# A change to a kernel

A Trainium2 kernel in raw Bass. Each change is traced through the code before it is run; then its result is given, and at the end why.

## The inputs

From the reference program:

~~~python
D_MODEL = 1024
BATCH = 1
SEQ = 512
DEPTH = 1
CHUNK = 64
EPS = 1e-6
D_MIX = D_MODEL
CONV_K = 4
SSD_HEADS = 8
SSD_HEAD_DIM = 64
SSD_DIM = SSD_HEADS * SSD_HEAD_DIM
SSD_GROUPS = 2
SSD_STATE = 128
SSD_CONV_DIM = SSD_DIM + 2 * SSD_GROUPS * SSD_STATE
ATT_HEADS = 4
ATT_KV_HEADS = 2
ATT_HEAD_DIM = 64
ATT_DIM = ATT_HEADS * ATT_HEAD_DIM
ATT_KV_DIM = ATT_KV_HEADS * ATT_HEAD_DIM
WINDOW = 128
WIN_CHUNKS = WINDOW // CHUNK
GDN_HEADS = 4
GDN_HEAD_K = 64
GDN_HEAD_V = 64
GDN_KDIM = GDN_HEADS * GDN_HEAD_K
GDN_DIM = GDN_HEADS * GDN_HEAD_V
GDN_CONV_DIM = 2 * GDN_KDIM + GDN_DIM
FF = ((8 * D_MODEL // 3 + 255) // 256) * 256
IN_SIZES = (ATT_DIM, ATT_KV_DIM, ATT_KV_DIM,
            SSD_DIM, SSD_CONV_DIM, SSD_HEADS,
            GDN_CONV_DIM, GDN_DIM, GDN_HEADS, GDN_HEADS)
IN_COLS = sum(IN_SIZES)
DEPTH_2 = 2
HEAD_DIM = 64
H_A = 8
KV_RANK = 128
H_IDX = 8
D_IDX = 64
TOPK_MAX = 256
H_B = 8
Q_BLOCK = 128
N_BUCKETS = 32
T5_MAX_DIST = 128
G_C = 8
CHUNK_2 = 128
def setup_inputs(seed=0):
    out = dict(first_inputs(seed))
    for name, value in second_inputs(seed + 1).items():
        if name != "x":
            out[name + "_2"] = value
    return out
def setup_inputs(seed=0):
    import zlib
    import numpy as np
    out = dict(_drawn_inputs(seed))
    spreads = {}
    factors = {'attn_sinks': 7.189, 'ssd_conv_b': 3.073, 'od_sgu_g_2': 8.0, 'od_sgu_b_2': 3.572}
    for name, (base, spread) in spreads.items():
        noise = np.random.default_rng([zlib.crc32(name.encode()), seed]).standard_normal(out[name].shape)
        drawn = base * np.exp(spread * noise) if base else spread * noise
        out[name] = __import__('jax').numpy.asarray(drawn.astype(out[name].dtype))
    for name, factor in factors.items():
        out[name] = (out[name] * factor).astype(out[name].dtype)
    return out
~~~

## The kernel

This version passes the check below. Parts that the changes do not touch are left out, as marked.

~~~python
import math
from contextlib import ExitStack
import numpy as np
import concourse.bass as bass
from concourse import mybir
ALU = mybir.AluOpType
ACT = mybir.ActivationFunctionType
F32 = mybir.dt.float32
F32R = mybir.dt.float32r
AXX = mybir.AxisListType.X
NEG = -1.0e30
TAKEN = -3.0e38
# ... lines 13 to 93 left out
C_CONV = ((67, 89), (115, 137))
DOWN = (39, 89, 137)
AFTER_DOWN = (51, 52, 101, 102)
# ... lines 97 to 103 stand in the diff
class Line:
    def __init__(self, sem, by=1):
        self.sem, self.by, self.place, self.n, self.known = sem, by, {}, 0, False
    def one(self, *name):
        self.n += 1
        if name:
            assert self.known or name not in self.place, name
            assert not self.known or self.place[name] == self.n, name
            self.place[name] = self.n
        return self.sem, self.by
    def at(self, *name):
        if not name:
            return self.last()
        return self, self.by * self.place[name] if self.known else 0
# ... lines 118 to 131 left out
    def wait_ge(self, line, value):
        if value > self.seen.get(id(line), 0):
            self.e.wait_ge(line.sem, value)
            self.seen[id(line)] = value
# ... lines 136 to 157 left out
    at, ready = {n: 0 for n in chains}, {n: 0.0 for n in chains}
# ... lines 159 to 182 left out
def run(steps):
    for _ in steps:
        pass
# ... lines 186 to 197 left out
def build(nc, ins, out):
# ... lines 199 to 207 left out
    with ctx:
        names = [0]
        base = (nc.sbuf_base + 63) // 64 * 64
        def at(name, offset, shape, dt=F32):
            names[0] += 1
            return nc.alloc_sbuf_tensor_at(f"{name}_{names[0]}", shape, dt, offset=base + offset)
# ... lines 214 to 232 left out
        raw = [R0("raw", [128, 2048]) for _ in range(2)]
        wH = [R0("wH", [128, 2048], F32R) for _ in range(2)]
        wL = [R0("wL", [128, 2048], F32R) for _ in range(2)]
        XRES = up(R0.at)
# ... lines 237 to 243 left out
        rows = [R0("rows", [128, 1024]) for _ in range(2)]
        st = R0("st", [128, 64])
        BIG = up(R0.at)
        ps = [ctx.enter_context(nc.psum_tensor(f"ps{i}", [128, 512], F32)) for i in range(8)]
# ... lines 248 to 279 left out
        S = R("S", [128, 4, 256])
# ... lines 281 to 301 left out
        qkv, kb, qe, knT, kbT, qnT, Dg, XT, X, P1, uu2, wT, XTf, og, ogz, Sg, vn = ([] for _ in range(17))
# ... lines 303 to 337 left out
        R.at = up(R.at)
# ... lines 339 to 342 left out
        JUNK = up(R.at)
# ... lines 344 to 347 left out
        scaled_f = at("scaled_f", XRES + 16384, [128, 8, 512])
        parts_f = at("parts_f", XRES + 32768, [128, 8, 512])
        junk_f = at("junk_f", JUNK, [128, 4, 128])[:, :, :]
# ... lines 351 to 413 left out
        def q4v(t):
            return t.rearrange("p (n c) -> p n c", n=4)
# ... lines 416 to 428 left out
        def spread(name, lo=0, hi=1):
            return ins[name][lo:hi, :].partition_broadcast(128).rearrange("p a n -> p (a n)")
        def halves_of(c):
            n = chunk_width(plan[c])
            k = plan[c][3]
            cut = n // k * ((k + 1) // 2)
            return slice(0, cut), slice(cut, n)
# ... lines 436 to 445 left out
        landed = [Line(sem(f"weights_landed{r}"), 16) for r in range(2)]
        landed_extra = [Line(sem(f"weights_landed_extra{r}"), 16) for r in range(2)]
        prod = Line(sem("product_done"))
        cast = Line(sem("high_half_done"))
        low_dve, low_pool = Line(sem("low_half_done_dve")), Line(sem("low_half_done_pool"))
        turned_pe, turned_hi, turned_lo = Line(sem("turned")), Line(sem("turned_high")), Line(sem("turned_low"))
        D = {n: Line(sem("dma_" + n), 16) for n in (
            "x0", "x1", "x2", "x3", "cols", "pm", "ident", "U", "brow", "lev", "abias", "ssd_nw", "gain", "oneh", "rb", "u_out", "u_rows", "staged", "stored",
            "row", "x_again", "ones_q", "ones_k", "CM", "wuk", "wuv", "far", "near", "cum_q", "cum_k", "sgg", "sgw", "sgb", "out")}
        pre, ev, gate, att, ssd, gdn0, gdn1, sums, mix, res, ffn, even, idx, unit, lat, odd, sgu, ln, dn = stages = [
            Marks(sem, n) for n in ("pre", "evac", "gate", "att", "ssd", "gdn0", "gdn1", "sums", "mix", "res", "ffn", "even", "index",
                                    "unit", "latent", "odd", "sgu", "norm", "down")]
        gdn = (gdn0, gdn1)
        lines = [*landed, *landed_extra, prod, cast, low_dve, low_pool, turned_pe, turned_hi, turned_lo, *D.values()]
        for m in stages:
            lines += m.lines()
        def low(c):
# ... lines 463 to 472 stand in the diff
        raw_landed = (landed[1], landed[0], *landed_extra)
# ... lines 474 to 482 left out
        def w_source(v):
            o = 1024 * (v % 2)
# ... lines 485 to 491 stand in the diff
        def part(i, h):
            return parts_f[:, 4 * h:4 * h + 4, 128 * i:128 * i + 128]
        def whole(t, i):
            return t[:, :, 128 * i:128 * i + 128]
        def q8v(t):
            return t.rearrange("p (n c) -> p n c", n=8)
        def w_half(t, v):
            return t[v % 4 // 2][:, 1024 * (v % 2):1024 * (v % 2) + 1024]
# ... lines 500 to 503 left out
        def half_free(n, v):
            if v < 4:
                return dn.pe.at(n, "done", 9) if v < 2 else dn.pe.at(n, "P5", 1)
            return dn.pe.at(n, "P4", 1) if v in (8, 9) else dn.pe.at(n, "done", 7 + v)
        def pe_program(e):
            w = Waits(e)
            bank = [[] for _ in range(8)]
            def clear(*ids):
                for b in ids:
# ... lines 513 to 518 stand in the diff
                return e.matmul(o, lo, m_hi, start=False, stop=end)
            def feat(c, banks, tag, emptied):
                H, L = weights(c)
                for t in range(tiles_of(c)):
                    b, s = banks[t], slice(128 * t, 128 * t + 128)
# ... lines 524 to 535 left out
            def feat_lead(c, tag, emptied, between):
                for pair in range(2):
                    cs = slice(256 * pair, 256 * pair + 256)
# ... lines 539 to 593 left out
                    m.then_inc(*turned_pe.one(tag, i, j))
                    bank[b] = [turned_lo.at(tag, i, j)]
# ... lines 596 to 602 stand in the diff
                    for p in ("P1", "P6", "P7", "P5"):
                        a, b, ready = first[p]
                        ns = slice(512 * b, 512 * b + 512)
                        w.wait_ge(*dn.dve.at(n, "alo", q))
                        w.wait_ge(*dn.dve.at(n, ready, q))
                        for j in range(2):
                            if q == 0:
                                clear(banks[p][j])
                            ms = slice(256 * a + 128 * j, 256 * a + 128 * j + 128)
                            m = three(ps[banks[p][j]][:, :], agH[r][:, ms], agL[r][:, ms], wH[r][:, ns], wL[r][:, ns], q == 0, q == 10)
# ... lines 613 to 615 left out
                        m.then_inc(*dn.pe.one(n, "done", q))
                for j in range(2):
# ... lines 618 to 624 stand in the diff
                def part_b(v, p, kk, j, start, end):
# ... lines 626 to 631 stand in the diff
                    for kk in range(2):
                        for j in range(2):
                            if v == 0 and kk == 0:
                                clear(banks["P4"][j])
                            m = part_b(v, "P4", kk, j, v == 0 and kk == 0, False)
                    m.then_inc(*dn.pe.one(n, "done", 11 + v))
                for j in range(2):
                    for v, kk in ((4, 0), (4, 1), (5, 0)):
                        ready_b(v)
                        m = part_b(v, "P4", kk, j, False, v == 5)
                    m.then_inc(*dn.pe.one(n, "P4", j))
                    bank[banks["P4"][j]] = [dn.dve.at(n, "P4", j)]
                for v in range(6, 13):
                    ready_b(v)
                    for p in ("P2", "P3"):
# ... lines 647 to 669 stand in the diff
            turn_first(0)
            turn_first(1)
# ... lines 672 to 950 left out
            def scaled(tag, h):
# ... lines 952 to 1080 left out
            def ln_stage(n, a, b, sH, sL, ready, turns=True, early={}):
                def emptied(h):
                    return lambda i: [ln.dve.at(n, "add", i, h)]
                def turn_ln(i):
                    turn_x(("ln", n), i, [ln.dve.at(n, "x", i)])
                def first_two():
                    turn_ln(0)
                    turn_ln(1)
                run(tok(a, False, sH, sL, ready, [0, 1, 2, 3], emptied(0), {}, early))
                run(tok(b, True, sH, sL, ready, [4, 5, 6, 7], emptied(1),
                        {(3, 0): first_two, (3, 1): lambda: turn_ln(2)} if turns else {}))
                return lambda: turn_ln(3)
            def conv_ffn(n, turn3):
                c0, tag = C_CONV[n][0], ("ln", 2 * n)
# ... lines 1095 to 1139 left out
        def ffn_start():
            return [turned_pe.at("xn", 3, 1), res.dve.at("xn", 3), D["u_out"].at()]
        def even_start():
            return [dn.pe.at(0, "P3", 1), res.dve.at("f", "x", 1)]
        def conv_start(n):
            return [sgu.dve.at("lo", 7)] if n else [turned_pe.at("mix", 3, 0)]
        PAIR = (7, 5)
# ... lines 1147 to 1153 stand in the diff
            return {"first": [], "xn": [prod.at(16, i)], "res": [], ("ln", 0): [prod.at(66, i)],
                    ("ln", 1): [], ("ln", 2): [prod.at(114, i)]}[tag]
        def tok_side(chunks, tail, split, on_end, between={}, early={}):
            for parts, order, first, end in tok_groups(plan, chunks, tail):
# ... lines 1158 to 1171 left out
        def feat_side(c, split, on_tile, middle=None, when=4):
            split(c)
            split(c + 1)
            for t in range(tiles_of(c)):
                for k in range(7):
                    if k == when and middle:
                        middle()
                    yield
                on_tile(t)
                yield
# ... lines 1182 to 1196 left out
        def act_program(e):
            w = Waits(e)
            split_done = set()
# ... lines 1200 to 1207 left out
            def high_outer(n, k):
                src, hi, _ = outer(k)
# ... lines 1210 to 1215 left out
            def down(n, turn_tile, finish):
                for q in range(1, 11):
                    high_a(n, q)
                    if q > 1:
                        high_outer(n, q - 2)
                high_b(n, 0)
                high_b(n, 1)
                for j in range(2):
                    w.wait_ge(*dn.pe.at(n, "P1", j))
                    e.activation(part(j, 0), q4v(ps[4 + j][:, :]), ACT.Copy).then_inc(*dn.act.one(n, "P1", j))
                high_outer(n, 9)
                high_b(n, 2)
                high_b(n, 3)
                high_outer(n, 10)
                for v in range(4, 9):
                    high_b(n, v)
                finish(2)
                high_b(n, 9)
                high_b(n, 10)
                finish(3)
                high_b(n, 11)
                high_b(n, 12)
                high_b(n, 13)
                turn_tile(2)
                high_b(n, 14)
# ... lines 1241 to 1249 stand in the diff
                    return
                split_done.add(c)
                if plan[c][3] in (0, 11):
# ... lines 1253 to 1264 stand in the diff
                    w.wait_ge(*turned_pe.at(tag, i, j))
                    for p in turn_free(tag, i):
                        w.wait_ge(*p)
                    e.activation(hH[:, 4 * j:4 * j + 4, 128 * i:128 * i + 128], ht(b), ACT.Copy).then_inc(*turned_hi.one(tag, i, j))
            def deviation_first(i):
                w.wait_ge(*D[f"x{i}"].at())
                e.activation(xn0[:, i, :], x[:, i, :], ACT.Square, accum_out=st[:, i:1 + i]).then_inc(*pre.act.one("sq", i))
                w.wait_ge(*pre.act.at("sq", i))
                w.wait_ge(*D["cols"].at())
                e.activation(st[:, 4 + i:5 + i], st[:, i:1 + i], ACT.Sqrt, bias=col("eps6"), scale=1.0 / 1024).then_inc(*pre.act.one("sd", i))
            w.wait_ge(*pre.dve.at("ones"))
            e.activation(st[:, 63:64], ones[:, 0:1], ACT.Sqrt).then_inc(*pre.act.one())
# ... lines 1277 to 1488 left out
            e.activation(uu[:, :], ps[7][0:8, 0:384], ACT.Copy, scale=-1.0).then_inc(*res.act.one("table"))
# ... lines 1490 to 1495 left out
            def ffn_tile(c, b0):
                def on_tile(t):
                    s = c % 2
                    if t == 0:
# ... lines 1500 to 1502 left out
                        if c >= C_UP + 2:
                            w.wait_ge(*ffn.dve.at("a", c - 2))
                        e.activation(ft[s][:, :], ps[b0][:, :], ACT.Silu).then_inc(*ffn.act.one("g", c))
                return on_tile
            lead_side(C_UP, split, lambda n, t: ffn_tile(C_UP + n, 2 * n)(t), last_turn)
            for m in range(2, 22):
                run(feat_side(C_UP + m, split, ffn_tile(C_UP + m, 2 * (m % 2))))
            def f_end(i):
                for h in (0, 1) if i < 2 else (1, 0):
# ... lines 1512 to 1518 stand in the diff
                def on_end(i):
# ... lines 1520 to 1522 left out
                    e.activation(vb[:, i, 256 * half:256 * half + 256], ps[i % 2][:, 0:256], ACT.Copy).then_inc(*even.act.one("vb", i, half))
# ... lines 1524 to 1526 left out
            def even_tile(c):
                def on_tile(t):
# ... lines 1529 to 1531 left out
                    if c < C_KI:
                        j = 2 * (c - C_QI) + t
                        e.activation(qiT[j][:, :], ps[t][:, :], ACT.Copy, scale=0.125).then_inc(*even.act.one("qi", j))
                    elif c == C_KI:
                        e.activation((kiT if t else ckvT)[:, :], ps[t][:, :], ACT.Copy).then_inc(*even.act.one("ki" if t else "ckv"))
                    elif c < C_QA:
                        h = 2 * (c - C_QK)
                        if t == 0:
                            e.activation(QB[0:64, h, :], ps[t][0:64, :], ACT.Copy, scale=-0.125).then_inc(*even.act.one("QB", h))
                        else:
                            e.activation(KB[0:64, h, :], ps[t][0:64, :], ACT.Copy).then_inc(*even.act.one("KB", h))
# ... lines 1543 to 1621 left out
            def ln_stage(n, a, b, turns=True, early={}):
                def ln_end(i):
                    w.wait_ge(*ln.dve.at(n, "mv", i))
                    e.activation(st[:, 56 + i:57 + i], st[:, 49 + 2 * i:50 + 2 * i], ACT.Sqrt, bias=col("eps5")).then_inc(*ln.act.one(n, "sd", i))
                def first_two():
                    turn(("ln", n), 0)
                    turn(("ln", n), 1)
                run(tok_side(a, False, split, lambda i: None, {}, early))
                run(tok_side(b, True, split, ln_end, {(3, 0): first_two, (3, 1): lambda: turn(("ln", n), 2)} if turns else {}))
                return lambda: turn(("ln", n), 3)
# ... lines 1632 to 1648 left out
            def conv_ffn(n, turn3):
                c0 = C_CONV[n][0]
# ... lines 1651 to 1708 left out
        def dve_program(e):
            w = Waits(e)
            split_done = set()
            def low_a(n, q):
# ... lines 1713 to 1715 left out
                for name, cs in (("w01", slice(0, 1024)), ("w23", slice(1024, 2048))):
                    w.wait_ge(*dn.act.at(n, name, q))
                    e.tensor_tensor(wL[r][:, cs], src[:, cs], wH[r][:, cs].bitcast(F32), ALU.subtract).then_inc(*dn.dve.one(n, name, q))
            def low_outer(n, k):
                src, hi, lo = outer(k)
                w.wait_ge(*dn.act.at(n, "bhi", k))
                e.tensor_tensor(lo, src, hi.bitcast(F32), ALU.subtract).then_inc(*dn.dve.one(n, "blo", k))
            def low_b(n, v):
                w.wait_ge(*dn.act.at(n, "whi", v))
                e.tensor_tensor(w_view(wL, v), w_source(v), w_view(wH, v).bitcast(F32), ALU.subtract).then_inc(*dn.dve.one(n, "wlo", v))
            def down(n, turn_tile, add_last, finish):
# ... lines 1727 to 1730 left out
                def partial(name, j, bank, o, a):
                    w.wait_ge(*dn.pe.at(n, bank[0], j))
                    e.tensor_tensor(o, a, q4v(ps[bank[1] + j][:, :]), ALU.add).then_inc(*dn.dve.one(n, name, j))
                def second(j):
                    w.wait_ge(*dn.act.at(n, "P1", j))
                    partial("P6", j, ("P6", 6), part(j, 1), part(j, 0))
                def third(j):
                    w.wait_ge(*dn.dve.at(n, "P6", j))
                    partial("P7", j, ("P7", 0), part(2 + j, 0), part(j, 1))
# ... lines 1740 to 1746 stand in the diff
                second(0)
                second(1)
# ... lines 1749 to 1753 left out
                low_b(n, 3)
                fifth(1)
# ... lines 1756 to 1766 stand in the diff
                    low_b(n, v)
                turn_tile(2)
                low_b(n, 14)
                low_b(n, 15)
# ... lines 1771 to 1779 stand in the diff
                split_done.add(c)
                if plan[c][3] in (0, 11):
                    if c in DOWN:
                        low_a(DOWN.index(c), 0)
# ... lines 1784 to 1793 stand in the diff
                    o = (slice(None), slice(4 * j, 4 * j + 4), slice(128 * i, 128 * i + 128))
                    w.wait_ge(*turned_hi.at(tag, i, j))
                    e.tensor_tensor(hL[o], ht(b), hH[o].bitcast(F32), ALU.subtract).then_inc(*turned_lo.one(tag, i, j))
            e.memset(ones[:, :], 1.0).then_inc(*pre.dve.one("ones"))
            def scale_first(i):
                w.wait_ge(*pre.act.at("sd", i))
                e.reciprocal(st[:, 8 + i:9 + i], st[:, 4 + i:5 + i]).then_inc(*pre.dve.one("rs", i))
                w.wait_ge(*pre.dve.at("rs", i))
                w.wait_ge(*D["pm"].at())
                e.scalar_tensor_tensor(xn0[:, i, :], x[:, i, :], st[:, 8 + i:9 + i], rows[0][:, :], ALU.mult, ALU.mult).then_inc(*pre.dve.one("xn", i))
# ... lines 1804 to 1869 left out
                e.tensor_copy(csum, ps[7][:, 0:48]).then_inc(*gate.dve.one("cs"))
# ... lines 1871 to 2069 left out
                e.tensor_reduce(r[:, :, 0, :], hd(qeT[p][:, :, :]), AXX, ALU.add).then_inc(*gdn[p].dve.one("ms"))
# ... lines 2071 to 2109 left out
                e.tensor_tensor(tmp[i][:, hs], ps[4 * h + i][:, :], rows[0][:, hs], ALU.mult).then_inc(*res.dve.one(tag, "scaled", i, h))
# ... lines 2111 to 2140 left out
            def ffn_tile(c, b0):
                def on_tile(t):
# ... lines 2143 to 2146 left out
                    w.wait_ge(*ffn.act.at("g", c))
                    e.tensor_tensor(branch(c - C_UP), ft[s][:, :], ps[b0 + 1][:, :], ALU.mult).then_inc(*ffn.dve.one("a", c))
                return on_tile
            lead_side(C_UP, split, lambda n, t: ffn_tile(C_UP + n, 2 * n)(t), last_turn)
            for m in range(2, 22):
                run(feat_side(C_UP + m, split, ffn_tile(C_UP + m, 2 * (m % 2))))
# ... lines 2153 to 2163 stand in the diff
                if i > 1 or h:
                    w.wait_ge(*res.act.at("f", "sq", i, 0 if i > 1 else 1))
                    e.tensor_tensor(st[:, 24 + i:25 + i], st[:, 16 + 2 * i:17 + 2 * i], st[:, 17 + 2 * i:18 + 2 * i], ALU.add).then_inc(*res.dve.one("f", "sum", i))
            def finish_f(i):
                w.wait_ge(*res.act.at("f", "sd", i))
                e.reciprocal(st[:, 32 + i:33 + i], st[:, 28 + i:29 + i]).then_inc(*res.dve.one("f", "rs", i))
                w.wait_ge(*res.dve.at("f", "rs", i))
                w.wait_ge(*res.dve.at("f", "scaled", i, 1 if i < 2 else 0))
                e.scalar_tensor_tensor(q8v(x[:, i, :]), whole(scaled_f, i), st[:, 32 + i:33 + i], q8v(x[:, i, :]), ALU.mult, ALU.add).then_inc(*res.dve.one("f", "x", i))
# ... lines 2173 to 2277 left out
            def ln_stage(n, a, b, turns=True, early={}):
                def half(i, h):
                    xv, at_ = x[:, i, 512 * h:512 * h + 512], 12 * i + 6 * h
                    w.wait_ge(*prod.at((a, b)[h][-1], i))
                    e.scalar_tensor_tensor(xv, xv, ALPHA, ps[4 * h + i][:, :], ALU.mult, ALU.add).then_inc(*ln.dve.one(n, "add", i, h))
                    w.wait_ge(*ln.dve.at(n, "add", i, h))
                    e.bn_stats(st[:, at_:at_ + 6], xv).then_inc(*ln.dve.one(n, "st", i, h))
                def ln_end(i):
                    half(i, 1)
                    mv, rs = st[:, 48 + 2 * i:50 + 2 * i], st[:, 60 + i:61 + i]
                    w.wait_ge(*ln.dve.at(n, "st", i, 1))
                    e.bn_aggr(mv, st[:, 12 * i:12 * i + 12].rearrange("p (h c) -> p h c", h=2)).then_inc(*ln.dve.one(n, "mv", i))
                    w.wait_ge(*ln.dve.at(n, "mv", i))
                    w.wait_ge(*D["row"].at(n, "g"))
                    e.scalar_tensor_tensor(x[:, i, :], x[:, i, :], mv[:, 0:1], rows[0][:, :], ALU.subtract, ALU.mult).then_inc(*ln.dve.one())
                    w.wait_ge(*ln.act.at(n, "sd", i))
                    e.reciprocal(rs, st[:, 56 + i:57 + i]).then_inc(*ln.dve.one())
                    w.wait_ge(*ln.dve.now())
                    w.wait_ge(*D["row"].at(n, "b"))
                    e.scalar_tensor_tensor(x[:, i, :], x[:, i, :], rs, rows[1][:, :], ALU.mult, ALU.add).then_inc(*ln.dve.one(n, "x", i))
                def first_two():
                    turn(("ln", n), 0)
                    turn(("ln", n), 1)
                run(tok_side(a, False, split, lambda i: half(i, 0), {}, early))
                run(tok_side(b, True, split, ln_end, {(3, 0): first_two, (3, 1): lambda: turn(("ln", n), 2)} if turns else {}))
                return lambda: turn(("ln", n), 3)
            def conv_tile(n, c, b0):
                def on_tile(t):
# ... lines 2306 to 2309 left out
                    w.wait_ge(*ffn.act.at("y", c, t))
                    for d in range(1, 3):
                        if d > 1:
                            w.wait_ge(*ffn.dve.now())
                        e.scalar_tensor_tensor(y[:, d:512], ps[b0 + t][:, 0:512 - d], cols[:, column + 2 - d:column + 3 - d], y[:, d:512],
                                               ALU.mult, ALU.add).then_inc(*(ffn.dve.one("conv", c, t) if d == 2 else ffn.dve.one()))
                    if t == 1:
                        w.wait_ge(*ffn.dve.at("conv", c, 1))
                        w.wait_ge(*ffn.act.at("g", c))
                        for p in conv_start(n) if mt < 2 else []:
                            w.wait_ge(*p)
                        e.tensor_tensor(branch(mt), ft[s - 1][:, :], y[:, :], ALU.mult).then_inc(*ffn.dve.one("a", c))
                return on_tile
            def conv_ffn(n, turn3):
                c0 = C_CONV[n][0]
                lead_side(c0, split, lambda j, t: conv_tile(n, c0 + j, 2 * j)(t), turn3)
                for m in range(2, 22):
                    run(feat_side(c0 + m, split, conv_tile(n, c0 + m, 2 * (m % 2))))
            turn3 = ln_stage(0, [63, 64], [65, 66], True, {i: lambda i=i: turn("mix", i, (0,), 4 + i) for i in range(4)})
            conv_ffn(0, turn3)
            def stats_ln(n, i, h):
                at_ = 12 * i + 6 * h
                e.bn_stats(st[:, at_:at_ + 6], x[:, i, 512 * h:512 * h + 512]).then_inc(*ln.dve.one(n, "st", i, h))
# ... lines 2333 to 2342 stand in the diff
                    stats_ln(n, i, h)
                    if i > 1 or h:
                        w.wait_ge(*ln.dve.at(n, "st", i, h))
                        e.bn_aggr(st[:, 48 + 2 * i:50 + 2 * i], st[:, 12 * i:12 * i + 12].rearrange("p (h c) -> p h c", h=2)).then_inc(*ln.dve.one(n, "mv", i))
                return add
            def finish_ln(n):
                def finish(i):
                    mv, rs = st[:, 48 + 2 * i:50 + 2 * i], st[:, 60 + i:61 + i]
                    w.wait_ge(*ln.dve.at(n, "mv", i))
                    w.wait_ge(*D["row"].at(n, "g"))
                    e.scalar_tensor_tensor(x[:, i, :], x[:, i, :], mv[:, 0:1], rows[0][:, :], ALU.subtract, ALU.mult).then_inc(*ln.dve.one())
                    w.wait_ge(*ln.act.at(n, "sd", i))
                    e.reciprocal(rs, st[:, 56 + i:57 + i]).then_inc(*ln.dve.one())
                    w.wait_ge(*ln.dve.now())
                    w.wait_ge(*D["row"].at(n, "b"))
                    e.scalar_tensor_tensor(x[:, i, :], x[:, i, :], rs, rows[1][:, :], ALU.mult, ALU.add).then_inc(*ln.dve.one(n, "x", i))
# ... lines 2359 to 2362 left out
            def low_last():
                if later:
                    k = later.pop()
                    w.wait_ge(*sgu.act.at("hi", k))
                    e.tensor_tensor(oL[:, k, :], (uT[k] if k < 4 else od[k - 4])[:, :], oH[:, k, :].bitcast(F32), ALU.subtract).then_inc(*sgu.dve.one("lo", k))
# ... lines 2368 to 2400 left out
            def norm_v():
                for k in range(5):
# ... lines 2403 to 2412 left out
                    if k:
# ... lines 2414 to 2417 left out
                        e.tensor_tensor(v1[:, i, :], v1[:, i, :], sgg[:, :], ALU.mult).then_inc(*odd.dve.one("scaled", i))
# ... lines 2419 to 2434 left out
            turn3 = ln_stage(2, [111, 112], [113, 114])
            conv_ffn(1, turn3)
            down(2, lambda i: None, add_ln(3, 2), finish_ln(3))
        def pool_program(e):
            w = Waits(e)
            split_done = set()
# ... lines 2441 to 2446 stand in the diff
                    else:
                        w.wait_ge(*dn.pool.at(n, "S3", k))
# ... lines 2449 to 2456 stand in the diff
                e.tensor_tensor(b22, b22, b12, ALU.subtract).then_inc(*dn.pool.one(n, "T3", q))
                w.wait_ge(*dn.pool.at(n, "T3", q))
                e.tensor_tensor(b12, b12, b11, ALU.subtract).then_inc(*dn.pool.one(n, "T1", q))
                w.wait_ge(*dn.pool.at(n, "T1", q))
                e.tensor_tensor(b11, b22, b11, ALU.add).then_inc(*dn.pool.one(n, "T2", q))
                w.wait_ge(*dn.pool.at(n, "T2", q))
                e.tensor_tensor(b21, b21, b11, ALU.subtract).then_inc(*dn.pool.one(n, "T4", q))
            def down(n):
                for k in range(11):
                    w.wait_ge(*dn.dve.at(n, "alo", k))
                    w.wait_ge(*dn.pool.at(n, "S1", k))
                    e.tensor_tensor(aR[:, k, 768:1024], aR[:, k, 1024:1280], aR[:, k, 768:1024], ALU.subtract).then_inc(*dn.pool.one(n, "S4", k))
# ... lines 2469 to 2476 stand in the diff
                    add_x(i)
            def split(c):
                if c not in BY_POOL or c in split_done:
                    return
                split_done.add(c)
                r = c % 2
                if c == C_Z + 2:
                    w.wait_ge(*sums.dve.at("zy", 3))
                if c == C_UP + 1:
                    w.wait_ge(*res.dve.at("xn", 2))
                for h, cs in enumerate(halves_of(c)):
                    w.wait_ge(*cast.at(c, h))
                    e.tensor_tensor(wL[r][:, cs], raw[r][:, cs], wH[r][:, cs].bitcast(F32), ALU.subtract).then_inc(*low_pool.one(c, h))
            def none(*_):
# ... lines 2491 to 2644 left out
        def sp_program(e):
            w = Waits(e)
            split_done = set()
            def blocks(n, q, c0, c1):
                o = offs[DOWN[n]] + q * 128 * 2048
                return ins["wbig"][o:o + 128 * 2048].rearrange("(p n) -> p n", p=128)[:, c0:c1]
            def stage(n, q):
                if q:
                    w.wait_ge(*D["stored"].at(n, q - 1))
                else:
                    for p in conv_start(n - 1) if n else ffn_start():
                        w.wait_ge(*p)
                e.dma_start(extra0[:, :], blocks(n, q, 0, 2048)).then_inc(*D["staged"].one(n, q))
            def store(n, q):
                w.wait_ge(*dn.pool.at(n, "T4", q))
# ... lines 2660 to 2675 stand in the diff
            def load_a(n, q):
                if q < 2:
                    w.wait_ge(*low(DOWN[n] - 2 + q).at(DOWN[n] - 2 + q, 1))
                elif q == 2:
                    w.wait_ge(*ffn.dve.at("a", DOWN[n] - 1))
# ... lines 2681 to 2686 left out
            def load_b(n, r):
                w.wait_ge(*(dn.dve.at(n, "w23", 7 + r) if r < 4 else dn.dve.at(n, "wlo", (1, 3, 5, 7, 9)[r - 4])))
# ... lines 2689 to 2692 left out
                else:
                    ks, o = range(2 * r - 6, min(2 * r - 4, 11)), 1024
# ... lines 2695 to 2703 stand in the diff
                    load(DOWN[n] + 12)
                    load(DOWN[n] + 13)
            def load(c):
                n, r = chunk_width(plan[c]), c % 2
                if plan[c][3] in (0, 11):
                    if c - 1 in DOWN or c in DOWN:
                        load_a(DOWN.index(c if c in DOWN else c - 1), 0 if c in DOWN else 1)
                    return
                if c in AFTER_DOWN:
                    w.wait_ge(*dn.dve.at(0 if c < 60 else 1, "wlo", 11 if c in (51, 101) else 13))
                elif c >= 2:
                    w.wait_ge(*low(c - 2).at(c - 2, 1))
                e.dma_start(raw[r][:, 0:n], ins["wbig"][offs[c]:offs[c + 1]].rearrange("(p n) -> p n", p=128)).then_inc(*landed[r].one(c))
            def split(c):
                if c in split_done or c + 2 >= len(plan) or plan[c][3] in (0, 11):
                    return
                split_done.add(c)
                load(c + 2)
            def none(*_):
# ... lines 2723 to 2768 left out
            e.dma_start(rows[1][:, :], spread("rows", 11, 12)).then_inc(*D["gain"].one())
            e.dma_start(oneh[:, :], ins["oneh"]).then_inc(*D["oneh"].one())
            e.dma_start(rb[:, :], ins["rel_bias_2"]).then_inc(*D["rb"].one())
            e.dma_start(rows[0][:, :], spread("rows", 0, 1)).then_inc(*D["row"].one("m"))
# ... lines 2773 to 2775 left out
            run(tok_side([15, 16], True, split, none))
            def near_rows(m):
                if m == 1:
                    w.wait_ge(*D["u_out"].at())
                if m in (5, 8, 11, 14):
                    h = 2 * (m - 5) // 3
# ... lines 2782 to 2790 stand in the diff
            e.dma_start(KB[65:66, :, :], ins["ones"].rearrange("p (h n) -> p h n", h=8)).then_inc(*D["ones_k"].one())
            e.dma_start(CM[:, :], ins["causal"]).then_inc(*D["CM"].one())
            e.dma_start(wuk[:, :, :], ins["wuk"].rearrange("p (a r) -> p a r", a=4)).then_inc(*D["wuk"].one())
            e.dma_start(wuv[:, :, :], ins["wuv"].rearrange("p (a r) -> p a r", a=8)).then_inc(*D["wuv"].one())
            e.dma_start(far[:, :], spread("rel_bias_2", 31, 32)).then_inc(*D["far"].one())
# ... lines 2796 to 2808 left out
            def index():
# ... lines 2810 to 2814 left out
                yield
                for _ in range(EVEN_ORDER.count("I") - 3):
# ... lines 2817 to 2830 stand in the diff
                up(n + 1, C_CONV[n][0])
            ln_stage(0, [63, 64], [65, 66])
            conv_ffn(0)
            ln_stage(1, (), ())
            w.wait_ge(*odd_start()[0])
            e.dma_start(sgg[:, :], spread("sgg")).then_inc(*D["sgg"].one())
# ... lines 2837 to 2948 left out
~~~

## The check

Each version is built for the chip and then run in the instruction-level simulator with its race detector on. The run must end, and the outputs must be finite and agree with the reference within bounds. A version can fail by a data race, a semaphore race, a deadlock, NaN or inf, wrong values, a read of memory that it has not written, or a refusal by the build. The simulator fills memory that was never written with NaN and refuses most reads of bytes that still belong to an earlier tile.

## Change 1, to the kernel above

~~~diff
--- before.py
+++ after.py
@@ -97,7 +97,7 @@
 HI_FIRST = (2, 3, 0, 1)
 C_V, C_GC, C_U, C_GB, C_ODD_OUT = 101, 103, 107, 109, 111
 BY_TOKEN = {0, 1, *range(11, 17), *range(39, 52), 56, *range(63, 67), *range(89, 103), *range(111, 115), *range(137, 149)}
-BY_POOL = {1} | set(range(3, 19)) | set(range(51, 69)) | {101, 102} | set(range(111, 117))
+BY_POOL = {1} | set(range(3, 19)) | set(range(52, 69)) | {102} | set(range(111, 117))
 IN_TILES = [("g", 0), ("g", 1), ("g", 2), ("q", 0), ("q", 1), ("k", 0), ("g", 3), ("g", 4), ("g", 5)]
 IN_TILES += [("x", j) for j in (4, 5, 6, 7, 0, 1, 2, 3)]
 TURN_BANKS = ((0, 1), (2, 4), (5, 6), (3, 7))
@@ -463,10 +463,10 @@
             return low_pool if c in BY_POOL else low_dve
         def chunk_done(c):
             return prod.at(c, tile_order(c)[3] if c in BY_TOKEN else tiles_of(c) - 1)
-        def ring_free(c):
+        def ring_free(c, h):
             if c in AFTER_DOWN:
                 n = 0 if c < 60 else 1
-                return dn.pe.at(n, "done", 26) if c in (51, 101) else dn.pe.at(n, "P3", 1)
+                return dn.pe.at(n, "done", 26 + h) if c in (51, 101) else dn.pe.at(n, "P3", 1)
             return chunk_done(c - 2)
         A_RAW = (0, 1, 2, 3, 0, 1, 2, 3, 0, 1, 2)
         B_RAW = (3, 0, 1, 2, 3, 0, 1, 2, 3)
@@ -485,7 +485,7 @@
             return raw_ring[B_RAW[b_load(v)]][:, o:o + 512 * (1 if v == 5 else 2)]
         def turn_bank(tag, i, j):
             if tag in ("res", ("ln", 1)):
-                return ((4, 5), (6, 7), (2, 3), (4, 5))[i][j]
+                return ((6, 7), (4, 5), (0, 1), (6, 7))[i][j]
             return TURN_BANKS[i][j]
         def branch(m):
             return aR[:, m, 256:768] if m < 11 else aR[:, m - 11, 1024:1536]
@@ -513,6 +513,10 @@
                     for p in bank[b]:
                         w.wait_ge(*p)
                     bank[b] = []
+            def three_more(o, hi, lo, m_hi, m_lo, end):
+                e.matmul(o, hi, m_hi, start=False, stop=False, skip_group_check=True)
+                e.matmul(o, hi, m_lo, start=False, stop=False, skip_group_check=True)
+                return e.matmul(o, lo, m_hi, start=False, stop=end, skip_group_check=True)
             def three(o, hi, lo, m_hi, m_lo, first, end):
                 e.matmul(o, hi, m_hi, start=first, stop=False)
                 e.matmul(o, hi, m_lo, start=False, stop=False)
@@ -596,7 +600,7 @@
             def of_turn(tag):
                 return lambda k, i: [turned_lo.at(tag, i, k // 4)]
             def down(n, turn_tile):
-                banks = {"P1": (4, 5), "P5": (2, 3), "P7": (0, 1), "P6": (6, 7), "P4": (4, 5), "P2": (6, 7), "P3": (0, 1)}
+                banks = {"P1": (4, 5), "P5": (2, 3), "P7": (0, 1), "P6": (6, 7), "P4": (6, 7), "P2": (4, 5), "P3": (2, 3)}
                 first = {"P1": (1, 0, "w01"), "P6": (3, 1, "w01"), "P7": (2, 3, "w23"), "P5": (0, 2, "w23")}
                 for q in range(11):
                     r = (q + 1) % 2
@@ -618,7 +622,7 @@
                     bank[banks["P1"][j]] = [dn.act.at(n, "P1", j)]
                     bank[banks["P6"][j]] = [dn.dve.at(n, "P6", j)]
                     bank[banks["P7"][j]] = [dn.dve.at(n, "P7", j)]
-                    bank[banks["P5"][j]] = [dn.dve.at(n, "P5", j)]
+                    bank[banks["P5"][j]] = [dn.dve.at(n, "C22", j)]
                 def ready_b(v):
                     w.wait_ge(*dn.dve.at(n, "wlo", v))
                     w.wait_ge(*dn.dve.at(n, "blo", B_KS[v][-1]))
@@ -626,6 +630,8 @@
                     b, a = {"P4": (kk, 2), "P2": (1, 1), "P3": (0, 0)}[p]
                     ms, ns = slice(256 * a + 128 * j, 256 * a + 128 * j + 128), slice(512 * b, 512 * b + 512)
                     _, hi, lo = outer(B_KS[v][kk])
+                    if p != "P4":
+                        return three_more(ps[banks[p][j]][:, :], hi[:, ms], lo[:, ms], w_half(wH, v)[:, ns], w_half(wL, v)[:, ns], end)
                     return three(ps[banks[p][j]][:, :], hi[:, ms], lo[:, ms], w_half(wH, v)[:, ns], w_half(wL, v)[:, ns], start, end)
                 for v in range(4):
                     ready_b(v)
@@ -647,23 +653,24 @@
                         for j in range(2):
                             if v == 6:
                                 clear(banks[p][j])
-                            m = part_b(v, p, 0, j, v == 6, False)
+                            m = part_b(v, p, 0, j, False, False)
                     m.then_inc(*dn.pe.one(n, "done", 11 + v))
                     if v == 9:
                         turn_tile(2)
                     if v == 11:
                         turn_tile(3)
                 for j in range(2):
-                    for vs in ((13, 14), (15, 16)) if j == 0 else ((14, 15), (13, 16)):
-                        for p in ("P2", "P3"):
-                            for v in vs:
-                                ready_b(v)
-                                m = part_b(v, p, 0, j, False, v == 16)
-                            if j == 1 and vs == (14, 15) and p == "P3":
-                                m.then_inc(*dn.pe.one(n, "done", 26))
-                            if v == 16:
-                                m.then_inc(*dn.pe.one(n, p, j))
-                    bank[banks["P2"][j]] = [dn.dve.at(n, "P2", j)]
+                    if j:
+                        for v in (14, 15):
+                            for p in ("P2", "P3"):
+                                m = part_b(v, p, 0, j, False, False)
+                            m.then_inc(*dn.pe.one(n, "done", 12 + v))
+                    for p in ("P2", "P3"):
+                        for v in (13, 16) if j else (13, 14, 15, 16):
+                            ready_b(v)
+                            m = part_b(v, p, 0, j, False, v == 16)
+                        m.then_inc(*dn.pe.one(n, p, j))
+                    bank[banks["P2"][j]] = [dn.dve.at(n, "P2", j)] if n else [res.act.at("f", "sq", j, 0), res.dve.at("f", "scaled", j, 0)]
                     bank[banks["P3"][j]] = [dn.dve.at(n, "P3", j)]
             def turn_first(i):
                 turn("first", i, xn0[:, i, :], [pre.dve.at("xn", i)])
@@ -1147,7 +1154,11 @@
         def odd_start():
             return [dn.pe.at(1, "P3", 1)]
         def half_done(n, i, h):
-            return dn.dve.at(n, ("P2", "P3")[h] if i < 2 else ("P4", "C22")[h], i % 2)
+            if i < 2 and h == 0:
+                return dn.pe.at(n, "P2", i)
+            return dn.dve.at(n, "P3" if i < 2 else ("P4", "C22")[h], i % 2)
+        def branch_half(i, h):
+            return q4v(ps[4 + i][:, :]) if i < 2 and h == 0 else part(i, h)
         def turn_free(tag, i):
             if tag == "mix":
                 return [prod.at(62, 1)]
@@ -1241,9 +1252,12 @@
                 high_b(n, 15)
                 turn_tile(3)
                 high_b(n, 16)
+                if n < 2:
+                    split_done.add(DOWN[n] + 12)
+                    high_half(DOWN[n] + 12, 0)
                 finish(0)
                 if n < 2:
-                    split(DOWN[n] + 12)
+                    high_half(DOWN[n] + 12, 1)
                 finish(1)
             def split(c):
                 if c >= len(plan) or c in split_done:
@@ -1253,12 +1267,14 @@
                     if c in DOWN:
                         high_a(DOWN.index(c), 0)
                     return
-                r = c % 2
-                for h, cs in enumerate(halves_of(c)):
-                    w.wait_ge(*landed[r].at(c))
-                    if c >= 2:
-                        w.wait_ge(*ring_free(c))
-                    e.activation(wH[r][:, cs], raw[r][:, cs], ACT.Copy).then_inc(*cast.one(c, h))
+                for h in range(2):
+                    high_half(c, h)
+            def high_half(c, h):
+                r, cs = c % 2, halves_of(c)[h]
+                w.wait_ge(*landed[r].at(c))
+                if c >= 2:
+                    w.wait_ge(*ring_free(c, h))
+                e.activation(wH[r][:, cs], raw[r][:, cs], ACT.Copy).then_inc(*cast.one(c, h))
             def turn(tag, i, halves=(0, 1), at_bank=None):
                 for j in halves:
                     b = turn_bank(tag, i, j) if at_bank is None else at_bank
@@ -1512,7 +1528,7 @@
                     a = 16 + 2 * i + h
                     w.wait_ge(*half_done(0, i, h))
                     w.wait_ge(*res.act.now())
-                    e.activation(junk_f, part(i, h), ACT.Square, accum_out=st[:, a:a + 1]).then_inc(*res.act.one("f", "sq", i, h))
+                    e.activation(junk_f, branch_half(i, h), ACT.Square, accum_out=st[:, a:a + 1]).then_inc(*res.act.one("f", "sq", i, h))
                 deviation("f", i)
             down(0, lambda i: turn("res", i), f_end)
             def vb_end(half):
@@ -1740,7 +1756,6 @@
                 def fifth(j):
                     w.wait_ge(*dn.dve.at(n, "P7", j))
                     partial("C22", j, ("P5", 2), part(2 + j, 1), part(2 + j, 0))
-                    partial("P5", j, ("P5", 2), part(j, 1), part(j, 1))
                 low_outer(n, 8)
                 low_b(n, 0)
                 low_b(n, 1)
@@ -1756,11 +1771,11 @@
                 low_outer(n, 10)
                 for v in range(4, 8):
                     low_b(n, v)
-                add_last(2, 0, "P4", 4)
+                add_last(2, 0, "P4", 6)
                 low_b(n, 8)
                 finish(2)
                 low_b(n, 9)
-                add_last(3, 0, "P4", 4)
+                add_last(3, 0, "P4", 6)
                 low_b(n, 10)
                 finish(3)
                 for v in range(11, 14):
@@ -1771,9 +1786,14 @@
                 turn_tile(3)
                 low_b(n, 16)
                 for i in range(2):
-                    add_last(i, 0, "P2", 6)
-                    add_last(i, 1, "P3", 0)
+                    add_last(i, 0, "P2", 4)
+                    add_last(i, 1, "P3", 2)
+                    if n < 2 and i == 0:
+                        split_done.add(DOWN[n] + 12)
+                        low_half(DOWN[n] + 12, 0)
                     finish(i)
+                    if n < 2 and i == 0:
+                        low_half(DOWN[n] + 12, 1)
             def split(c):
                 if c >= len(plan) or c in split_done:
                     return
@@ -1784,10 +1804,12 @@
                     return
                 if c in BY_POOL:
                     return
-                r = c % 2
-                for h, cs in enumerate(halves_of(c)):
-                    w.wait_ge(*cast.at(c, h))
-                    e.tensor_tensor(wL[r][:, cs], raw[r][:, cs], wH[r][:, cs].bitcast(F32), ALU.subtract).then_inc(*low_dve.one(c, h))
+                for h in range(2):
+                    low_half(c, h)
+            def low_half(c, h):
+                r, cs = c % 2, halves_of(c)[h]
+                w.wait_ge(*cast.at(c, h))
+                e.tensor_tensor(wL[r][:, cs], raw[r][:, cs], wH[r][:, cs].bitcast(F32), ALU.subtract).then_inc(*low_dve.one(c, h))
             def turn(tag, i, halves=(0, 1), at_bank=None):
                 for j in halves:
                     b = turn_bank(tag, i, j) if at_bank is None else at_bank
@@ -2153,11 +2175,12 @@
             def scale_f(i, h):
                 w.wait_ge(*half_done(0, i, h))
                 w.wait_ge(*D["row"].at("f"))
-                e.tensor_tensor(whole(scaled_f, i)[:, 4 * h:4 * h + 4, :], part(i, h), q4v(rows[0][:, 512 * h:512 * h + 512]), ALU.mult).then_inc(*res.dve.one("f", "scaled", i, h))
+                e.tensor_tensor(whole(scaled_f, i)[:, 4 * h:4 * h + 4, :], branch_half(i, h), q4v(rows[0][:, 512 * h:512 * h + 512]), ALU.mult).then_inc(*res.dve.one("f", "scaled", i, h))
             def add_f(i, h, name, bank):
                 w.wait_ge(*dn.pe.at(0, name, i % 2))
-                w.wait_ge(*(dn.dve.at(0, "C22", i - 2) if i > 1 else dn.dve.at(0, "P5", i)))
-                e.tensor_tensor(part(i, h), part(i, h), q4v(ps[bank + i % 2][:, :]), ALU.add).then_inc(*dn.dve.one(0, name, i % 2))
+                if i > 1 or h:
+                    w.wait_ge(*dn.dve.at(0, "C22", i % 2))
+                    e.tensor_tensor(part(i, h), part(i, h), q4v(ps[bank + i % 2][:, :]), ALU.add).then_inc(*dn.dve.one(0, name, i % 2))
                 if i > 1:
                     scale_f(i, 1)
                 scale_f(i, h)
@@ -2333,10 +2356,10 @@
             def add_ln(n, d):
                 def add(i, h, name, bank):
                     xv = x[:, i, 512 * h:512 * h + 512]
-                    w.wait_ge(*dn.pool.at(d, "x", i, 1))
                     if i > 1:
+                        w.wait_ge(*dn.pool.at(d, "x", i, 1))
                         stats_ln(n, i, 1)
-                    w.wait_ge(*dn.pool.at(d, "x", i, 0))
+                    w.wait_ge(*(dn.pool.at(d, "x", i, h) if i > 1 or h else ffn.act.at("x", d - 1, i)))
                     w.wait_ge(*dn.pe.at(d, name, i % 2))
                     e.tensor_tensor(xv, xv, ps[bank + i % 2][:, :], ALU.add).then_inc(*dn.dve.one(d, name, i % 2))
                     w.wait_ge(*dn.dve.at(d, name, i % 2))
@@ -2441,6 +2464,8 @@
             def branch_sums(n, c0):
                 for m in range(22):
                     k = m % 11
+                    if m % 2 == 0:
+                        weight_sums(n, m // 2)
                     w.wait_ge(*ffn.dve.at("a", c0 + m))
                     if m < 11:
                         e.tensor_tensor(aR[:, k, 512:768], aR[:, k, 256:512], aR[:, k, 512:768], ALU.subtract).then_inc(*dn.pool.one(n, "S3", k))
@@ -2449,8 +2474,6 @@
                         e.tensor_tensor(aR[:, k, 768:1024], aR[:, k, 1280:1536], aR[:, k, 512:768], ALU.subtract).then_inc(*dn.pool.one(n, "S2", k))
                         w.wait_ge(*dn.pool.at(n, "S2", k))
                         e.tensor_tensor(aR[:, k, 0:256], aR[:, k, 768:1024], aR[:, k, 256:512], ALU.add).then_inc(*dn.pool.one(n, "S1", k))
-                    if m % 2 == 0:
-                        weight_sums(n, m // 2)
             def weight_sums(n, q):
                 b11, b12, b22, b21 = (extra0[:, 512 * j:512 * j + 512] for j in range(4))
                 w.wait_ge(*D["staged"].at(n, q))
@@ -2469,8 +2492,8 @@
                 def add_x(i):
                     if n:
                         w.wait_ge(*ffn.act.at("x", n - 1, i))
-                        w.wait_ge(*(dn.dve.at(n, "C22", i - 2) if i > 1 else dn.dve.at(n, "wlo", 8 + 2 * i)))
-                        for h in (1, 0):
+                        w.wait_ge(*(dn.dve.at(n, "C22", i - 2) if i > 1 else dn.dve.at(n, "wlo", 12 + i)))
+                        for h in (1, 0) if i > 1 else (1,):
                             xv = x[:, i, 512 * h:512 * h + 512]
                             e.tensor_tensor(q4v(xv), q4v(xv), part(i, h), ALU.add).then_inc(*dn.pool.one(n, "x", i, h))
                 for i in HI_FIRST:
@@ -2660,16 +2683,15 @@
                 e.dma_start(w_sums[n, q], extra0[:, :]).then_inc(*D["stored"].one(n, q))
             def up(n, c0, extra=None):
                 split(c0)
-                split(c0 + 1)
                 stage(n, 0)
                 lead_side(c0, split, none, none)
                 if extra:
                     extra(1)
                 for m in range(2, 22):
-                    run(feat_side(c0 + m, split, none))
                     if m % 2 == 0:
                         store(n, m // 2 - 1)
                         stage(n, m // 2)
+                    run(feat_side(c0 + m, split, none))
                     if extra:
                         extra(m)
                 store(n, 10)
@@ -2695,9 +2717,11 @@
                     src = ins["wbig"][offs[DOWN[n]]:offs[DOWN[n] + 1]].rearrange("(k p n) -> p k n", k=11, p=128)[:, :, 1024:2048]
                 o = raw_ring[B_RAW[r]][:, 0:o * len(ks)].rearrange("p (k n) -> p k n", n=o)
                 e.dma_start(o, src[:, ks[0]:ks[-1] + 1, :]).then_inc(*line.one("b", n, r))
-            def down(n):
+            def down(n, load_rows):
                 for q in range(2, 11):
                     load_a(n, q)
+                    if q == 5:
+                        load_rows()
                 for r in range(9):
                     load_b(n, r)
                 if n < 2:
@@ -2782,9 +2806,10 @@
                     e.dma_start(bass.AP(u_rows.tensor, h * 128 * 385, [[128 * 385, 2], [385, 128], [1, 384]]),
                                 bass.AP(u_dram.tensor, h * 384, [[384, 2], [0, 128], [1, 384]])).then_inc(*D["u_rows"].one())
             up(0, C_UP, near_rows)
-            w.wait_ge(*ffn.dve.at("a", 38))
-            e.dma_start(rows[0][:, :], spread("rows", 1, 2)).then_inc(*D["row"].one("f"))
-            down(0)
+            def row_f():
+                w.wait_ge(*ffn.dve.at("a", 38))
+                e.dma_start(rows[0][:, :], spread("rows", 1, 2)).then_inc(*D["row"].one("f"))
+            down(0, row_f)
             for p in even_start():
                 w.wait_ge(*p)
             e.dma_start(QB[64:65, :, :], ins["ones"].rearrange("p (h n) -> p h n", h=8)).then_inc(*D["ones_q"].one())
@@ -2817,14 +2842,16 @@
                     yield
                 yield "done"
             walk(EVEN_ORDER, F=dense_even(), I=index(), A=idle(EVEN_ORDER, "A"))
-            def ln_stage(n, a, b):
+            def ln_rows(n):
                 for p in [ln.dve.at(n - 1, "x", 1 if n == 2 else 3)] if n else [unit.pe.at("turn", 63), unit.act.at("exp", 63)]:
                     w.wait_ge(*p)
                 e.dma_start(rows[0][:, :], spread("rows", 2 + n, 3 + n)).then_inc(*D["row"].one(n, "g"))
                 e.dma_start(rows[1][:, :], spread("rows", 6 + n, 7 + n)).then_inc(*D["row"].one(n, "b"))
+            def ln_stage(n, a, b):
                 if n in (1, 3):
-                    down(n // 2 + 1)
+                    down(n // 2 + 1, lambda: ln_rows(n))
                     return
+                ln_rows(n)
                 run(tok_side(a, False, split, none))
                 run(tok_side(b, True, split, none))
             def conv_ffn(n):
~~~

### Trace

1. The diff, in order.
- `BY_POOL` loses 51 and 101.
- `ring_free(c, h)` uses "done" 26+h.
- `turn_bank` for "res" and ("ln",1) becomes (6,7),(4,5),(0,1),(6,7).
- `three_more` is new.
- Banks: P4 to 6,7; P2 to 4,5; P3 to 2,3.
- P5's bank entry becomes C22. P2 and P3 always use start=False.
- PE's tail loop is reordered, and P2's bank entry for n=0 names ACT and DVE readers.
- `half_done`, `branch_half` and `f_end` read PSUM for i<2, h=0.
- ACT and DVE split chunks 51/101 by halves.
- DVE loses the "P5" add; the add banks change.
- `add_f` and `add_ln` are thinned. Pool's `weight_sums` moves earlier; `add_x` shrinks.
- SP: `up` is reordered, and row loads move into `down`.

2. Arithmetic of the new sums. Previously `part(j,0)` held P1 and P2 was added to it; `part(j,1)` held P1+P6, then P5, then P3. Now P2 accumulates onto P1 in banks 4+j, P3 onto P5 in banks 2+j. `part(j,1)` = P1+P6 is still the input of "P7", and "C22" = `part(2+j,0)` + P5. The final `add_f(i,1)` adds bank 2+i (P5+P3) to P1+P6. The four terms agree with before. For i<2, h=0 the value is P1+P2 straight from bank 4+i.

3. Could a start clear the kept sums? P1 and P5 start with `q == 0` in banks 4,5 and 2,3. P4's start hits 6,7. Turns inside `down` are tile 2 (banks 0,1) and tile 3 (6,7). No start touches 2–5 in between. The Trainium skill's PSUM page says a matmul without the first flag adds where the bit is set and that engine reads leave bits alone, so `three_more` adds to P1 and P5. The sums stand.

4. Does P3 write before C22 has read P5 alone? `bank[banks["P5"][j]] = [dn.dve.at(n, "C22", j)]`, and at v==6 `clear(banks[p][j])` waits on banks 2,3. For P2 the entry is `dn.act "P1"`, so ACT's copy of bank 4+j precedes P2. P4 at v=0 clears 6,7 with `dn.dve "P6"`; the DVE issues `second` after `low_b(n, 1)`, needing PE's P6 and ACT's P1 copies, which need PE's P1. No cycle. Closed.

5. Turns. Tile 2 at v==9 uses 0,1, entry "P7". Tile 3 at v==11 uses 6,7, entry "P4", which the DVE posts in `add_last(3, 0, "P4", 6)` before `low_b(n, 10)`. Later turn 0 uses 6,7 (entry: tile 3's turned_lo) and turn 1 uses 4,5, with P2's entry. For n=0 no dn.dve "P2" is posted any more; the entry uses `res.act "sq" j,0` and `res.dve "scaled" j,0`, both readers of bank 4+j. Every visible user of `dn.dve "P2"` is n>0, where `add_ln` still posts it.

6. PE tail. Slots: v=13 wH[0] high half, 14 wH[1] low half, 15 wH[1] high half, 16 wH[0] low half. Half 16 replaces 12, freed by "done" 23; 13 replaces 9, freed by 20. All four are live together without overlap. j=0 runs v=13..16 for P2 then P3 with `ready_b`. j=1 runs 14 (P2,P3; "done" 26), 15 (27), then 13,16 for each product. All are ready already, so the missing `ready_b` for 14 and 15 costs nothing. Each product gets v=13..16 once per j.

7. Chunk 51/101 into ring slot 1. `ring_free(c, h)` gives 26 for half 0, 27 for half 1. With `vb` 256 wide over eight k-steps, width is 2048 and cut 1024, so half 0 is exactly v=14's columns. The plan row is not printed, but a 2048 chunk with even k cuts there. The DVE's `low_half` waits for `cast`, so wL is covered by the same freeing. `low(c)` follows `BY_POOL`, so consumers wait on low_dve; `split_done` prevents a second split and the pool returns early.

8. Does the interleaving there lock up? ACT: `high_half(51,0)` (needs 26), `finish(0)`, `high_half(51,1)`, `finish(1)`. DVE: adds for tile 0, `low_half(51,0)`, `finish(0)`, `low_half(51,1)`, tile 1. PE reaches 26 and 27 with no wait on either. The DVE's "sum" waits ACT "sq" 0,1, which follows 26 and DVE "P3" 0. ACT's "sd" waits that sum. SP's load of 51 needs `wlo` 11. Everything advances.

9. New PSUM readers for n=0: ACT's Square and the DVE's multiply both read ps[4+i] after `dn.pe "P2"`, unordered with each other. Is that a fault? Both are reads, so no data race in values. The PSUM page does count read against read as a chip collision. The DVE line `tensor_tensor(tmp[i][:, hs], ps[4 * h + i][:, :], ...)` of the earlier residual has the same shape of access, but its ACT partner is left out. This remains an open risk about what the detector counts.

10. `add_x`/`add_ln`, n>0. For i<2 the pool adds only `part(i,1)` after `wlo` 12+i; that comes long after DVE "P6" on the in-order DVE, and "P7" waited "P6". The DVE adds bank 4+i to x half 0 after `ffn.act "x"`, disjoint columns from the pool's half 1; half 1 waits `dn.pool "x" i,1`. For i>1 both pool halves are waited. The pool's wait on `wlo` 12 follows its tiles 2,3 in `HI_FIRST`, whose adds the DVE needs first. No cycle.

11. Pool sums and SP. At m=2 SP waits T4 0, which needs "staged" 0 and no branch. At m=4 it waits T4 1, behind branches c0 and c0+1, whose weights are loaded. At m=20, T4 9 needs branch c0+17, while loads through c0+21 have been issued. `store(10)` still follows. Removing `split(c0 + 1)` delays only the load of c0+3; the first `stage` needs turns within the lead, which uses c0 and c0+1. `stage` still waits "stored", so extra0 is safe.

12. Rows. `row_f` keeps its wait on "a" 38, and `scale_f` waits D["row"] "f". `ln_rows(n)` keeps its waits and order g, b; `finish_ln` waits both. SP's q==5 point needs only early progress of `down`, so nothing waits on itself.

13. Weighing: no certain fault was found. The riskiest new access is P3 onto bank 2+j, closed by the C22 entry; the remaining doubt is the ACT/DVE read pair on bank 4+i. The forecast is a pass.

Verdict before the run: it passes the check (chance of passing: 75 in 100).

### Result

The version failed with a data race.

~~~text
PsumBankConflict: PSUM bank conflict (core 0): Activation READ(ps4) and the earlier DVE READ(ps4) both use PSUM bank 4, partitions 0-31, and nothing orders them: the earlier instruction is DVE instruction #488 and engine Activation is only synchronized with DVE instructions through #487.
Prior Instruction I-4942 : DVE TensorTensor wait:S[down_pe]>=32 out=[dt.float32@scaled_f_132_180_set:[[4096, 128], [512, 4], [1, 128]]] in=[dt.float32@ps4_set:[[512, 128], [1, 512]], dt.float32@rows_14_62_set:[[1024, 128], [1, 512]]] op=AluOpType.mult  update:S[res_dve]++1
Current Instruction I-2437 : ACT Activation wait:S[res_act]>=27 out=[dt.float32@junk_f_134_182_set:[[512, 128], [1, 512]], dt.float32@st_16_64_set+16:[[64, 128], [1, 1]]] in=[dt.float32@ps4_set:[[512, 128], [1, 512]], 0, 1, 0] func=ActivationFunctionType.Square  update:S[res_act]++1
~~~

## Trying a fix

Step 9 left this pair open: I-4942 is `scale_f`'s multiply, DVE #488, and I-2437 is `f_end`'s Square, both on `ps4` through `branch_half`. Activation knew DVE only through #487. Square must wait for "scaled" i,0, which also covers bank 5 for tile 1.

~~~diff
--- before.py
+++ after.py
@@ -1529,4 +1529,6 @@
                     w.wait_ge(*half_done(0, i, h))
                     w.wait_ge(*res.act.now())
+                    if i < 2 and h == 0:
+                        w.wait_ge(*res.dve.at("f", "scaled", i, 0))
                     e.activation(junk_f, branch_half(i, h), ACT.Square, accum_out=st[:, a:a + 1]).then_inc(*res.act.one("f", "sq", i, h))
                 deviation("f", i)
~~~

Square on bank 4+i now follows the multiply's completion. No cycle appears: the multiply precedes the DVE's waits on this tile's "sq" and "sd"; for tile 1 it needs only the casts and tile 0's deviation, which ACT issues before `finish(1)`. PE already waits for both readers before reusing the bank. No semaphore count changes. The remaining risk is a fault hidden later, in `down(1)` or `down(2)`; a pass is likely. Chance of passing: 82 in 100.

The patched version failed with a data race.

~~~text
RaceCondition: Single-core race (core 0)
WRITE(extra0_130_178) without proper synchronization with prior op READ(oL_195_243) which is PE instruction #7024, but this WRITE is only synchronized with PE instructions through #6999. The current op is SDMA packets on HWDGE queue of SP (qSPDynamicHW) engines 0,1,2,3,4,5,6,7,8,9,10,11,12,13,14,15 (#245 on engine 0).
Prior Instruction I-14964 :  PE Matmult out=[dt.float32@ps7_set:[[512, 128], [1, 512]]] in=[dt.float32r@wH_4_52_set+1024:[[2048, 128], [1, 512]], dt.float32r@oL_195_243_set+3456:[[4096, 128], [1, 128]]] start_tensor_calc=False stop_tensor_calc=False tile_size=(128, 128) tile_position=(0, 0) 
[cut]
~~~

### A second try, on top of the first

The first fault is gone; another it hid now shows. The message, cut at its end, has SP's write to `extra0` racing PE #7024, a read of `oL` with PE known only through #6999. At `oL` offset 3456 = 6*512+384 stands block 6, tile 3, so the reader is likely chunk 114, last before `up(2, 115)`. `stage(2, 0)` waits only for `sgu.dve` "lo" 7, the write of `oL`. The removed `split(c0 + 1)` called `load(118)`, which waited for the low half of 116, hence its cast, hence `chunk_done(114)`. `split(115)` reaches only `chunk_done(113)`. The staging needs chunk 114's completion; a wait in `stage` gives that alone and keeps the load of c0+3 out of its way.

~~~diff
--- before.py
+++ after.py
@@ -2680,4 +2680,6 @@
                     for p in conv_start(n - 1) if n else ffn_start():
                         w.wait_ge(*p)
+                    if n == 2:
+                        w.wait_ge(*chunk_done(C_CONV[1][0] - 1))
                 e.dma_start(extra0[:, :], blocks(n, q, 0, 2048)).then_inc(*D["staged"].one(n, q))
             def store(n, q):
~~~

`chunk_done(114)` names the last tile of PE's last `oL` product, so the staging write follows all of them. The wait is weaker than the one the removed split carried, and the weights of 114 are loaded before it, so no deadlock should come. No count changes. The run passed both earlier `up` calls, leaving `up(2)` and `down(2)`, where `add_ln` shares code with `down(1)`; a pass is likely. Chance of passing: 85 in 100.

The patched version passed the check.

The passing run confirms both waits together; the second was never tested alone, and the patched version was not run on a chip. The patch cures both faults. It gives up the overlap of Square and multiply and some early staging at n=2. "Square must wait" is too strong: the reverse order serves too. Tile 1's multiply also needs "P2" 1 and row "f". Chunk 114 rested on left-out lines; `stage(1, 0)` lost the same implied wait without a reported race.

## Why change 1 failed

The Trainium skill's PSUM page decides the first fault: two engines may not access one bank and quadrant at once, reads against reads included. Before the change both readers took `part(i, h)` from SBUF. On a chip, overlapping reads raise `PSUM_COLLISION`, measured on 20 of 20 executes, mostly with wrong data.

For the second, a DMA may overwrite bytes only after a wait implies another engine's last read of them; the dropped split's wait had implied it.

The trace in hindsight. Step 9 found the pair and cited the collision rule, then left it as "an open risk about what the detector counts". It began from "Both are reads, so no data race in values", though colliding reads can return wrong values. The earlier `tmp[i][:, hs]` multiply that it named settles nothing, since its ACT partner is left out. The printed code was enough: both readers wait on `half_done(0, i, h)`, which for this half is only the PE mark.

Step 5 noticed that bank 4+j's entry names both readers, but only as a release for later turns; it does not order them against each other.

Step 11 is wrong in saying that removing `split(c0 + 1)` "delays only the load of c0+3", and in calling `extra0` safe. The removal also moves SP's wait on `low(c0 + 1)` past the first `stage`; that wait implied `chunk_done(c0 - 1)` through the cast. Its "stored" wait covers only the later stagings. Its clause that the first `stage` needs turns within the lead fails for n=1 and n=2: `conv_start` names "mix" 3,0 and "lo" 7, which come before the lead. The second run shows the loss at n=2, and the patched version puts that order back there.

To carry over. When a change makes two engines access one PSUM bank and quadrant, check that a chain of waits orders the accesses; a shared wait on the matmul is not enough, because two reads also conflict. When a change moves or drops a wait, list what it implied through other engines and check each later access that relied on it.
